# A change to a kernel

A Trainium2 kernel in raw Bass. Each change is traced through the code before it is run; then its result is given, and at the end why.

## The inputs

From the reference program:

~~~python
D_MODEL = 1024
BATCH = 1
SEQ = 1024
DEPTH = 1
DEC_BATCH = 8
DEC_SEQ = 8
PAST_LEN = 256
PAGE_SIZE = 128
N_META = 16
HEAD_DIM = 64
D_ATT = D_MODEL // 2
N_HEADS = D_ATT // HEAD_DIM
D_SSM = D_MODEL // 4
SSM_GROUP = 16
N_SSM_GROUPS = D_SSM // SSM_GROUP
SSM_STATE = 64
D_POOL = D_MODEL // 4
POOL_WINDOWS = (2, 4, 8, 16)
POOL_GROUP = D_POOL // len(POOL_WINDOWS)
POOL_BUF = max(POOL_WINDOWS) - 1
D_IN = 3 * D_ATT + N_HEADS + D_SSM + D_POOL
Q_BLOCK = 128
SCALE = HEAD_DIM ** -0.5
N_EXPERTS = 16
N_EXPERT_GROUPS = 4
EXPERTS_PER_GROUP = N_EXPERTS // N_EXPERT_GROUPS
TOP_K = 2
D_EXPERT = D_MODEL // 4
ALPHA = (2 * DEPTH) ** 0.25
BETA = (8 * DEPTH) ** -0.25
LN_EPS = 1e-5
NEG_INF = -1e30
DT_MIN = 1e-3
DT_MAX = 1e-1
kernel_name = 'hybrid_fox_s5_pool_moe_step'
~~~

The reference program's inputs, by name, type and shape:

~~~text
x_prompt: float32 [1, 1024, 1024]
x_sample: float32 [8, 8, 1024]
cache_k: float32 [20, 1, 128, 8, 64]
cache_v: float32 [20, 1, 128, 8, 64]
cache_logf: float32 [20, 1, 128, 8]
page_table: int32 [8, 2]
state_ssm_re: float32 [8, 1, 16, 64]
state_ssm_im: float32 [8, 1, 16, 64]
state_pool: float32 [8, 1, 15, 256]
meta_tokens: float32 [16, 1024]
ln0_g: float32 [1024]
ln0_b: float32 [1024]
w_in: float32 [1, 1024, 2056]
b_forget: float32 [1, 8]
ssm_lam_re: float32 [1, 16, 64]
ssm_lam_im: float32 [1, 16, 64]
ssm_log_dt: float32 [1, 16]
ssm_b_re: float32 [1, 16, 64, 16]
ssm_b_im: float32 [1, 16, 64, 16]
ssm_c_re: float32 [1, 16, 16, 64]
ssm_c_im: float32 [1, 16, 16, 64]
ssm_d: float32 [1, 256]
w_glu: float32 [1, 256, 256]
b_glu: float32 [1, 256]
w_pool: float32 [1, 4, 64, 64]
s_pool: float32 [1, 256]
w_out: float32 [1, 1024, 1024]
ln1_g: float32 [1, 1024]
ln1_b: float32 [1, 1024]
w_router: float32 [1024, 16]
b_router: float32 [16]
w_gate: float32 [1, 16, 1024, 256]
w_up: float32 [1, 16, 1024, 256]
w_down: float32 [1, 16, 256, 1024]
ln2_g: float32 [1, 1024]
ln2_b: float32 [1, 1024]
~~~

## The kernel

This version passes the check below. Parts that the changes do not touch are left out, as marked.

~~~python
import math
from contextlib import ExitStack, contextmanager
import concourse.bass as bass
from concourse import mybir
F32 = mybir.dt.float32
I32 = mybir.dt.int32
ALU = mybir.AluOpType
ACT = mybir.ActivationFunctionType
AX = mybir.AxisListType.X
P = 128
D = 1024
KD = D // P
SEQ, META = 1024, 16
NPR = META + SEQ
BS, TS = 8, 8
NSA = BS * TS
TOK = NPR + NSA
NT = (TOK + P - 1) // P
TP = NT * P
H, HD = 8, 64
DA = H * HD
# ... lines 22 to 25 left out
PAGE, NPAGE, NPOOL = 128, 2, 20
PAST = PAGE * NPAGE
NPAIR = 8
# ... lines 29 to 34 left out
E, EG, DE = 16, 4, 256
MAIN, REM = 128, 32
CAP = MAIN + REM
NOV = 2 * TOK // (CAP + 1)
# ... lines 39 to 41 left out
NEG = -1e30
# ... lines 43 to 47 left out
        self.eng, self.sem, self.n = eng, sem, 0
# ... lines 49 to 52 left out
def bcast_rows(ap, n):
    return ap.rearrange("(a w) -> a w", a=1).to_broadcast([n, ap.shape[0]])
SSMN = 64
AR = 21120
# ... lines 57 to 62 left out
def hybrid_step(nc, A, O):
    ctx = ExitStack()
    with ctx:
        def sb(name, shape, dt=F32):
            return ctx.enter_context(nc.sbuf_tensor(name, shape, dt))
        made = []
        def sem(name):
            made.append(nc.alloc_semaphore(name=name))
            return made[-1]
# ... lines 72 to 80 left out
        bank = [duo[i // 2][:, 512 * (i % 2):512 * (i % 2) + 512] for i in range(8)]
        score_slot = duo[0:2]
        ctx.enter_context(nc.allow_non_contiguous_dma(reason="small parameter vectors"))
        ident = sb("ident", [P, P])
        causal = sb("causal", [P, P])
        xT = sb("xT", [P, KD, TP])
        mixT = sb("mixT", [P, KD, TP])
# ... lines 88 to 94 left out
        arena = sb("arena", [P, AR])
        x_park = nc.dram_tensor("x_park", (NT, P, D), F32).ap()
# ... lines 97 to 100 left out
        def carve(at, *shape, names=""):
            n = math.prod(shape)
            return arena[:, at:at + n], at + n
        o = 0
        a_, o = carve(o, 2, TP)
        uT = a_.rearrange("p (m t) -> p m t", m=2)
        a_, o = carve(o, NPAIR, CH)
        U4_flat = a_
        U4 = a_.rearrange("p (q c) -> p q c", q=NPAIR)
        a_, o = carve(o, 2, LINE)
        line = a_.rearrange("p (m n) -> p m n", m=2)
        a_, o = carve(o, 2, NPAIR, CHP)
        Etab = a_.rearrange("p (r q c) -> p r q c", r=2, q=NPAIR)
        at_XS = o
        a_, o = carve(o, 2, NPAIR, CHP + 4)
        XS = a_.rearrange("p (r q c) -> p r q c", r=2, q=NPAIR)
        at_CA = o
        a_, o = carve(o, 2, NPAIR, (L + 1) * 32)
        CA = a_.rearrange("p (r q n) -> p r q n", r=2, q=NPAIR)
        a_, o = carve(o, NPAIR, 2, P)
        WT = a_.rearrange("p (q r n) -> p q r n", q=NPAIR, r=2)
        a_, o = carve(o, NPAIR, P)
# ... lines 123 to 126 left out
        vflat = v_tok[:, :, :].rearrange("p t n -> p (t n)")
# ... lines 128 to 133 left out
        par = sb("par", [P, 40, NPAIR])
# ... lines 135 to 143 left out
        with phase() as (mem, block):
            def tmp(name, shape):
                return mem.enter_context(nc.sbuf_tensor(name, shape, F32))
            XSL = 6
# ... lines 148 to 303 left out
                def project(c, u):
                    key, w, m = UNITS[u]
                    n = 4 * c + u
                    c0, cn = CHUNKS[c]
                    if c == 0:
                        pe.wait_ge(s_ld[key], 16)
                    if u == 0:
                        pe.wait_ge(s_copied, 6 * c + 6)
                    if n >= 2:
                        pe.wait_ge(s_free, n - 1)
                    for k in range(KD):
                        last = T.matmul(bank[2 + n % 2][:, 0:cn], w[:, k, m * P:(m + 1) * P],
                                        xT[:, k, c0:c0 + cn], start=(k == 0), stop=(k == KD - 1))
                    last.then_inc(s_mm, 1)
# ... lines 318 to 370 left out
                def centre(t):
                    s = t % XSL
                    act.wait_ge(s_var, t + 1)
                    S.activation(st[s][:, 15:16], st[s][:, 14:15], ACT.Sqrt).then_inc(s_std, 1)
                    act.wait_ge(s_nb, t + 1)
                    S.activation(xin[s], xin[s], ACT.Identity, bias=st[s][:, 17:18],
                                 scale=st[s][:, 16:17]).then_inc(s_cen, 1)
# ... lines 378 to 437 left out
                def centre(t):
                    s = t % XSL
                    dve.wait_ge(s_std, t + 1)
                    link(V.reciprocal(st[s][:, 16:17], st[s][:, 15:16]))
                    V.tensor_scalar(st[s][:, 17:18], st[s][:, 12:13], st[s][:, 16:17], -1.0,
                                    ALU.mult, ALU.mult).then_inc(s_nb, 1)
# ... lines 444 to 954 left out
# ... lines 955 to 960 stand in the diff
            o = 0
            a_, o = carve(o, KD, P)
# ... lines 963 to 1012 left out
            GROUPS = ((0, 4), (4, 8), (8, 9))
# ... lines 1014 to 1058 left out
            s_ko = [sem(f"a_out_k{n}") for n in range(3)]
# ... lines 1060 to 1065 stand in the diff
                G = nc.gpsimd
                pool.dma_start(wk_s, w_in[:, :, DA:DA + P]).then_inc(s_w["k"], 16)
# ... lines 1068 to 1086 left out
            def _(sp):
                kp = O["k_prompt"][0, 0].rearrange("t h d -> t (h d)")
                ks = O["k_sample"].rearrange("b l t h d -> (b l t) (h d)")
                def rows(i):
                    if i >= 2:
                        sp.wait_ge(s_free, bank_of[i - 2, NT - 1, 1] + 1)
                    sp.dma_start(nb[i % 2], gate_sums[1:2, 2 * i:2 * i + 2, 0:NPR].to_broadcast([P, 2, NPR])
# ... lines 1094 to 1099 stand in the diff
                for n, (dst, r0, span) in enumerate(((x_slots, 0, E * CAP // 2), (x_slots, E * CAP // 2, E * CAP // 2),
                                                     (y_park, E * CAP, TP), (y_park, E * CAP + TP, TP + 2 * P))):
                    for r in range(r0, r0 + span, 4 * P):
                        nr = min(4 * P, r0 + span - r)
# ... lines 1104 to 1109 stand in the diff
                    k1 = turned[i - 1, NT - 1, 1] + 1 if i else 1
# ... lines 1111 to 1113 left out
                    sp.dma_start(kp[8 * P:NPR, cols], k_tok[0:META, 8, :]).then_inc(s_ko[1], 16)
# ... lines 1115 to 1125 stand in the diff
                ring = [0]
                taken = [0, 0]
                def fill_bank():
                    n = ring[0]
                    if n >= 4:
                        pe.wait_ge(s_free, n - 3)
# ... lines 1132 to 1138 left out
                def project(i, u):
                    key, w = (("k", wk_s), ("q", wq_s))[u // 3]
                    c0, cn = CHUNKS_T[u % 3]
                    b = fill_bank()
                    if u % 3 == 0:
                        pe.wait_ge(s_w[key], 16 * i + 16)
                    for k in range(KD):
                        last = T.matmul(b[:, 0:cn], w[:, k, :], xT[:, k, c0:c0 + cn], start=(k == 0), stop=(k == KD - 1))
                    last.then_inc(s_ring, 1)
# ... lines 1148 to 1420 left out
        dump = sb("dump", [P, 2])
# ... lines 1422 to 1431 stand in the diff
            kT = a_.rearrange("p (b a n) -> p b a n", b=2, a=4)
# ... lines 1433 to 1454 left out
# ... lines 1455 to 1466 stand in the diff
            def small(*shape):
                n = math.prod(shape)
                ap = arena[:, cursor[0]:cursor[0] + n]
                cursor[0] += n
                if len(shape) == 1:
# ... lines 1472 to 1481 stand in the diff
            scr = small(NT * 2, E).rearrange("p (t c) e -> p t c e", c=2)
# ... lines 1483 to 1488 left out
            pref4, pref16, cap16, end16, e16, nth = small(NG4), small(E), small(E), small(E), small(E), small(NOV)
# ... lines 1490 to 1500 stand in the diff
            ln = [mem.enter_context(nc.sbuf_tensor(f"ln1_st{s}", [P, 20], F32)) for s in range(3)]
            DW = KD * DE
# ... lines 1503 to 1513 left out
            at = 5 * KD * CAP
            hid = [mall[:, at + 2 * CAP * n:at + 2 * CAP * (n + 1)].rearrange("p (j n) -> p j n", j=2) for n in range(6)]
# ... lines 1516 to 1522 stand in the diff
            dg = [[vflat[:, P * (2 * t + c):P * (2 * t + c + 1)] for c in range(2)] for t in range(NT)]
# ... lines 1524 to 1528 left out
            B_HT, B_LG, B_SC, B_K, B_PT, B_OUT = 2, 4, 5, (6, 7), 6, 7
# ... lines 1530 to 1537 stand in the diff
# ... lines 1538 to 1540 left out
            s_mx = sem("d_maxima")
            s_ex = sem("d_exponentials")
# ... lines 1543 to 1551 left out
# ... lines 1552 to 1561 stand in the diff
# ... lines 1562 to 1565 left out
            s_gn = sem("c_gained")
            s_h = sem("c_h_ready")
            s_ht = sem("c_h_turned")
# ... lines 1569 to 1575 stand in the diff
            s_sl = sem("t_slots")
# ... lines 1577 to 1624 left out
            def overflow(eng, prologue, body, epilogue):
# ... lines 1626 to 1632 left out
# ... lines 1633 to 1667 stand in the diff
# ... lines 1668 to 1692 left out
                def store_rest(g):
                    sp.wait_ge(s_yA, out_no(4 * g + 3) + 2)
                    sp.wait_ge(s_yD, out_no(4 * g + 3) + 2)
# ... lines 1696 to 1714 stand in the diff
# ... lines 1715 to 1764 left out
                for t in range(NT):
# ... lines 1766 to 1771 left out
                    else:
                        sp.dma_start(yp[t * P - META:SEQ, :], h_all[0:META, t, :]).then_inc(s_o[s], 16)
                        sp.dma_start(O["y_sample"].rearrange("b t d -> (b t) d"),
                                     h_all[META:META + NSA, t, :]).then_inc(s_o[s], 16)
                for s in range(SLOTS):
                    sp.wait_ge(s_o[s], 16 * len(range(s, NT, SLOTS)) + (16 if s == (NT - 1) % SLOTS else 0))
# ... lines 1778 to 1784 stand in the diff
                        if t == NT - 1:
                            pe.wait_ge(s_uc, 4)
# ... lines 1787 to 1796 stand in the diff
                    for half in range(2):
                        if t >= 1:
                            pe.wait_ge(s_hc, 2 * t - 1 + half)
                        for k in range(4):
                            kk = 4 * half + k
                            last = T.transpose(bank[B_HT + half][:, k * P:(k + 1) * P],
# ... lines 1803 to 1809 stand in the diff
                                            w_r[:, k, :], start=(k == 0), stop=(k == KD - 1))
                    last.then_inc(s_gs, 1)
                def route_parts(t):
                    pe.wait_ge(s_hc, 2 * t + 2)
                    if t == 0:
# ... lines 1815 to 1824 stand in the diff
                                            start=(k == 0), stop=(k == 1), tile_position=(0, 32 * g))
                    last.then_inc(s_pa, 1)
                def route(t):
                    pe.wait_ge(s_pk, t + 1)
                    T.matmul(bank[B_LG][:, LO:LO + E], part[t % 2], pick[:, :], start=True, stop=True).then_inc(s_lg, 1)
# ... lines 1830 to 1844 stand in the diff
                        elif d >= 1 and c == 0:
# ... lines 1846 to 1852 left out
                        last.then_inc(s_kt, 1)
# ... lines 1854 to 1861 stand in the diff
                            b = 2 * d + i
                            rows, at = slice(64 * i, 64 * i + 64), (0, 64 * i)
# ... lines 1864 to 1876 left out
                def turn_probabilities(d):
                    pe.wait_ge(s_ex, d + 1)
                    for j in range(3):
                        w = min(P, NK - j * P)
# ... lines 1881 to 1887 stand in the diff
# ... lines 1888 to 1954 left out
                def down_rest(g):
                    pe.wait_ge(s_yA, out_no(4 * g + 3) + 1)
                    pe.wait_ge(s_yD, out_no(4 * g + 3) + 1)
                    for half in range(2):
                        for j in range(2):
                            for n in range(4):
                                e = 4 * g + n
                                last = T.matmul(bank[6 + half][REM * n:REM * (n + 1), :], hid[e % 6][:, j, MAIN:CAP],
# ... lines 1963 to 2004 stand in the diff
# ... lines 2005 to 2049 left out
                    last.then_inc(s_w1, 1)
# ... lines 2051 to 2060 stand in the diff
                                 scale=ln[s][:, 16:17]).then_inc(s_cen, 1)
# ... lines 2062 to 2083 left out
                for t in range(NT):
                    d, dec = t // 2, t < BS
                    if dec and t % 2 == 0:
# ... lines 2087 to 2092 stand in the diff
                        keys(d, 1)
                    elif dec:
# ... lines 2095 to 2097 left out
                            act.wait_ge(s_ot, d)
# ... lines 2099 to 2114 stand in the diff
                        S.copy(xall[:, e % 5, 4 * half:4 * half + 4, 0:MAIN],
# ... lines 2116 to 2178 left out
            def _(pool):
# ... lines 2180 to 2188 left out
                chain(G.affine_select(out=minus, in_=minus, compare_op=ALU.is_ge, fill=0.0, base=0,
                                      pattern=[[1, NK]], channel_multiplier=-1))
# ... lines 2191 to 2198 stand in the diff
                chain(G.iota(end16, [[CAP, E]], base=CAP, channel_multiplier=0, **imp))
# ... lines 2200 to 2203 left out
                def scatter(b):
                    pool.wait_ge(s_sl, b + 1)
                    pool.wait_ge(s_h, BATCH[b][1])
                    for t in range(*BATCH[b]):
                        rows = min(P, TOK - t * P)
                        for c in range(2):
                            G.indirect_dma_start(
                                out=x_slots, out_offset=bass.IndirectOffsetOnAxis(ap=slot_i[0:rows, t, c:c + 1], axis=0),
                                in_=h_all[0:rows, t, :], in_offset=None).then_inc(s_sct, 16)
                pool.wait_ge(s_gb[1], 16)
                for t in range(NT):
                    pool.wait_ge(s_gn, t + 1)
# ... lines 2216 to 2224 stand in the diff
                    for t in range(NT):
# ... lines 2226 to 2261 left out
            def _(dve):
                V = nc.vector
# ... lines 2264 to 2270 stand in the diff
                    s = t % 3
                    dve.wait_ge(s_res, t + 1)
                    V.bn_stats(ln[s][:, 0:6], h_all[:, t, 0:512])
# ... lines 2274 to 2279 stand in the diff
                                    ALU.mult, ALU.mult).then_inc(s_nb, 1)
                def gained(t):
                    dve.wait_ge(s_cen, t + 1)
                    V.tensor_tensor(h_all[:, t, :], h_all[:, t, :], gb[:, 0, :], ALU.mult).then_inc(s_gn, 1)
                def shift_logits(t):
                    s = t % 3
                    dve.wait_ge(s_nb, t + 1)
                    chain(V.scalar_tensor_tensor(shift_l[:, t, :], gsum[:, 0, :], ln[s][:, 17:18], gsum[:, 1, :],
                                                 ALU.mult, ALU.add))
                    dve.wait_ge(s_lg, t + 1)
                    V.scalar_tensor_tensor(shift_l[:, t, :], bank[B_LG][:, LO:LO + E], ln[s][:, 16:17], shift_l[:, t, :],
                                           ALU.mult, ALU.add).then_inc(s_lr, 1)
# ... lines 2292 to 2296 left out
                def maxima(d):
                    dve.wait_ge(s_sc, d + 1)
                    if d >= 1:
                        dve.wait_ge(s_wo, d)
                    V.tensor_reduce(st[:, 0:1], bank[B_SC][:, 0:NK], AX, ALU.max, negate=True).then_inc(s_mx, 1)
                    dve.wait_ge(s_ex, d + 1)
                    V.reciprocal(st[:, 2:3], st[:, 1:2]).then_inc(s_rc, 1)
# ... lines 2304 to 2319 left out
                def tt(o_, a, b, op):
                    chain(V.tensor_tensor(o_, a, b, op))
                def inner(x, n):
# ... lines 2323 to 2328 stand in the diff
                    ts = slice(t0, t1)
                    dve.wait_ge(s_lc, t1)
# ... lines 2331 to 2335 left out
                    V.tensor_tensor(pq[:, :, 0:3], b4[:, :, 0:3], b4[:, :, 1:4], ALU.add)
# ... lines 2337 to 2365 stand in the diff
                    chain(V.reciprocal(wsum[:, ts], wsum[:, ts]))
                    tt(wsel[:, ts, :], wsel[:, ts, :], inner(wsum[:, ts], 2), ALU.mult)
                def slots(b):
                    t0, t1 = BATCH[b]
                    n = t1 - t0
                    ts = slice(t0, t1)
# ... lines 2372 to 2380 stand in the diff
                    chain(V.tensor_reduce(slotf[:, ts, :], scr[:, ts, :, :], AX, ALU.add))
# ... lines 2382 to 2384 left out
                    V.tensor_copy(slot_i[:, ts, :], slotf[:, ts, :]).then_inc(s_sl, 1)
# ... lines 2386 to 2406 left out
                V.tensor_copy(new_rows[0:TS, :], minus[0:TS, 0:TS])
# ... lines 2408 to 2460 stand in the diff
                    V.tensor_copy(dst[:, 512:D], bank[7]).then_inc(s_yD, 1)
# ... lines 2462 to 2548 left out
    for name, shape in _OUTS:
# ... lines 2550 to 2553 left out
~~~

## The check

Each version is built for the chip and then run in the instruction-level simulator with its race detector on. The run must end, and the outputs must be finite and agree with the reference within bounds. A version can fail by a data race, a semaphore race, a deadlock, NaN or inf, wrong values, a read of memory that it has not written, or a refusal by the build. The simulator fills memory that was never written with NaN and refuses most reads of bytes that still belong to an earlier tile.

## Change 1, to the kernel above

~~~diff
--- before.py
+++ after.py
@@ -955,6 +955,21 @@
         W_O_AT = AR - KD * D
         w_oh = [arena[:, W_O_AT + KD * 512 * (1 - n):W_O_AT + KD * 512 * (2 - n)].rearrange("p (k n) -> p k n", k=KD)
                 for n in range(2)]
+        h_all = xT[:, :, :].rearrange("p k t -> p (k t)").rearrange("p (t d) -> p t d", d=D)
+        kc = arena[:, 0:2 * NPAGE * DA].rearrange("p (b j n) -> p b j n", b=2, j=NPAGE)
+        vc = arena[:, 2 * NPAGE * DA:4 * NPAGE * DA].rearrange("p (b j n) -> p b j n", b=2, j=NPAGE)
+        pflat = par[:, :, :].rearrange("p a q -> p (a q)")
+        lc = pflat[:, 0:BS * NPAGE * H].rearrange("p (s h) -> p s h", h=H)
+        lfn = pflat[:, BS * NPAGE * H:BS * NPAGE * H + BS * H].rearrange("p (b h) -> p b h", b=BS)
+        ptab = sb("ptab", [1, BS * NPAGE], I32)
+        w_r = sb("w_r", [P, KD, E])
+        gcol = sb("gcol", [P, 2, KD])
+        br = sb("br", [P, E])
+        ck = A["cache_k"].rearrange("n l p h d -> n (l p) (h d)")
+        cv = A["cache_v"].rearrange("n l p h d -> n (l p) (h d)")
+        cl = A["cache_logf"].rearrange("n l p h -> n (l p) h")
+        def page(sp, b, j):
+            return sp.value_load(ptab[0:1, b * NPAGE + j:b * NPAGE + j + 1], min_val=0, max_val=NPOOL - 1)
         with phase() as (mem, block):
             def tmp(name, shape):
                 return mem.enter_context(nc.sbuf_tensor(name, shape, F32))
@@ -1060,6 +1075,11 @@
             s_woa = sem("a_out_weights")
             fills = [0, 0]
             s_fill = [sem(f"a_unused_rows_filled{n}") for n in range(2)]
+            s_tab = sem("a_page_table")
+            s_lg = sem("a_past_gates_loaded")
+            s_pr = sem("a_router_parameters_loaded")
+            s_kv = sem("a_first_pages_loaded")
+            s_xl = sem("a_stream_loaded")
             w_in = A["w_in"][0].rearrange("(k p) n -> p k n", p=P)
             @block.gpsimd
             def _(pool):
@@ -1094,6 +1114,7 @@
                                  ).then_inc(s_nb[i % 2], 16)
                 rows(0)
                 rows(1)
+                sp.dma_start(ptab[:, :], A["page_table"].rearrange("(a b) j -> a (b j)", a=1)).then_inc(s_tab, 16)
                 wo = A["w_out"][0].rearrange("(k p) n -> p k n", p=P)
                 sp.dma_start(w_oh[0], wo[:, :, 0:512]).then_inc(s_woa, 16)
                 fill = xT[:, :, :].rearrange("p k t -> p (k t)")
@@ -1104,6 +1125,16 @@
                         sp.dma_start(dst[r:r + nr, :].rearrange("(p a) d -> p (a d)", p=P),
                                      fill[:, 0:nr * D // P]).then_inc(s_fill[n % 2], 16)
                         fills[n % 2] += 16
+                sp.dma_start(w_r[:, :, :], A["w_router"].rearrange("(k p) n -> p k n", p=P)).then_inc(s_pr, 16)
+                sp.dma_start(gcol[:, 0, :], A["ln1_g"][0].rearrange("(k p) -> p k", p=P)).then_inc(s_pr, 16)
+                sp.dma_start(gcol[:, 1, :], A["ln1_b"][0].rearrange("(k p) -> p k", p=P)).then_inc(s_pr, 16)
+                sp.dma_start(br[:, :], bcast_rows(A["b_router"], P)).then_inc(s_pr, 16)
+                sp.dma_start(lfn[0:TS, :, :], O["logf_sample"].rearrange("b l t h -> t (b l) h")).then_inc(s_lg, 16)
+                sp.wait_ge(s_tab, 16)
+                for b in range(BS):
+                    for j in range(NPAGE):
+                        sp.dma_start(lc[:, b * NPAGE + j, :], cl[bass.ds(page(sp, b, j), 1), :, :]
+                                     .rearrange("a p n -> p (a n)")).then_inc(s_lg, 16)
                 for i in range(4):
                     cols = slice(i * P, i * P + P)
                     k0 = turned[i - 1, NT - 1, 0] + 3 if i else 2
@@ -1115,11 +1146,25 @@
                     sp.dma_start(ks[:, cols], k_tok[META:META + NSA, 8, :]).then_inc(s_ko[2], 16)
                     if i >= 1 and i < 3:
                         rows(i + 1)
+                for n in range(2):
+                    sp.wait_ge(s_fill[n], fills[n])
+                sp.wait_ge(s_ring, of_rows[3, 5] + 1)
+                sp.wait_ge(s_free, bank_of[2, NT - 1, 1] + 1)
+                for i in range(2):
+                    for j in range(NPAGE):
+                        sp.dma_start(kc[:, i, j, :], ck[bass.ds(page(sp, i, j), 1), :, :]
+                                     .rearrange("a p n -> p (a n)")).then_inc(s_kv, 16)
+                        sp.dma_start(vc[:, i, j, :], cv[bass.ds(page(sp, i, j), 1), :, :]
+                                     .rearrange("a p n -> p (a n)")).then_inc(s_kv, 16)
+                for t in range(NT):
+                    sp.dma_start(h_all[:, t, :], x_park[t]).then_inc(s_xl, 16)
                 for s in s_ko:
                     sp.wait_ge(s, 64)
-                for n in range(2):
-                    sp.wait_ge(s_fill[n], fills[n])
                 sp.wait_ge(s_woa, 16)
+                sp.wait_ge(s_pr, 64)
+                sp.wait_ge(s_lg, 16 * (BS * NPAGE + 1))
+                sp.wait_ge(s_kv, 16 * 4 * NPAGE)
+                sp.wait_ge(s_xl, 16 * NT)
             @block.tensor
             def _(pe):
                 T = nc.tensor
@@ -1422,10 +1467,7 @@
         with phase() as (mem, block):
             o = 0
             NK = PAST + TS
-            a_, o = carve(o, 2, NPAGE, DA)
-            kc = a_.rearrange("p (b j n) -> p b j n", b=2, j=NPAGE)
-            a_, o = carve(o, 2, NPAGE, DA)
-            vc = a_.rearrange("p (b j n) -> p b j n", b=2, j=NPAGE)
+            o = 4 * NPAGE * DA
             a_, o = carve(o, 2, DA)
             vn = a_.rearrange("p (b n) -> p b n", b=2)
             a_, o = carve(o, 2, 4, NK)
@@ -1455,12 +1497,8 @@
             at = BS * 320
             lf_q = vflat[:, at:at + BS * NPAGE * 64].rearrange("p (s n) -> p s n", n=64)
             at += BS * NPAGE * 64
-            lc = vflat[:, at:at + BS * NPAGE * H].rearrange("p (s h) -> p s h", h=H)
-            at += BS * NPAGE * H
             new_q = vflat[:, at:at + BS * 64].rearrange("p (b n) -> p b n", b=BS)
             at += BS * 64
-            lfn = vflat[:, at:at + BS * H].rearrange("p (b h) -> p b h", b=BS)
-            at += BS * H
             hot = vflat[:, at:at + NOV * E].rearrange("p (a b) -> p a b", b=E)
             assert at + NOV * E <= NT * DA
             cursor = [o]
@@ -1472,10 +1510,9 @@
                     return ap
                 return ap.rearrange("p (a b) -> p a b", b=shape[1])
             NG4 = E // EG
-            BATCH = ((0, 4), (4, 7), (7, 8), (8, 9))
+            BATCH = ((0, 4), (4, 6), (6, 8), (8, 9))
             before = small(P)
             all1 = small(P)
-            valid = small(NT)
             aff, biased, both = (small(NT, E) for _ in range(3))
             masked = biased
             sel = small(NT * 2, E).rearrange("p (t c) e -> p t c e", c=2)
@@ -1490,11 +1527,7 @@
             tokrow, away = small(NT, 2), small(NT, 2)
             cnt, nov, upto_ = small(E), small(E), small(E)
             assert cursor[0] <= W_O_AT, cursor[0]
-            br = mem.enter_context(nc.sbuf_tensor("br", [P, E], F32))
-            ptab = mem.enter_context(nc.sbuf_tensor("ptab", [1, BS * NPAGE], I32))
-            w_r = mem.enter_context(nc.sbuf_tensor("w_r", [P, KD, E], F32))
             w_rg = mem.enter_context(nc.sbuf_tensor("w_rg", [P, KD, 32], F32))
-            gcol = mem.enter_context(nc.sbuf_tensor("gcol", [P, 2, KD], F32))
             gsum = mem.enter_context(nc.sbuf_tensor("gsum", [P, 2, E], F32))
             pick = mem.enter_context(nc.sbuf_tensor("pick", [P, E], F32))
             shift_l = mem.enter_context(nc.sbuf_tensor("shift_l", [P, NT, E], F32))
@@ -1516,7 +1549,6 @@
             gate_src = A["w_gate"][0].rearrange("e (p k) f -> e p (k f)", p=P)
             up_src = A["w_up"][0].rearrange("e (p k) f -> e p (k f)", p=P)
             down_src = A["w_down"][0].rearrange("e (j p) d -> e p j d", p=P)
-            h_all = xT[:, :, :].rearrange("p k t -> p (k t)").rearrange("p (t d) -> p t d", d=D)
             SLOTS = 8
             ya = [arena[:, D * s:D * (s + 1)] for s in range(SLOTS)]
             yb = [arena[:, D * (SLOTS + s):D * (SLOTS + s + 1)] for s in range(SLOTS)]
@@ -1530,8 +1562,6 @@
             LO, RK, TOT = 128, 192, 320
             s_k = [sem(f"d_keys_loaded{i}") for i in range(2)]
             s_vl = sem("d_values_loaded")
-            s_l = sem("d_gates_loaded")
-            s_tab = sem("d_page_table")
             s_zero = sem("d_cleared")
             s_cst = sem("d_constants")
             s_kt = sem("d_keys_turned")
@@ -1552,10 +1582,8 @@
             s_pa = sem("c_logit_parts")
             s_pk = sem("c_logit_parts_taken")
             s_lr = sem("c_logits_shifted")
-            s_wr = sem("c_router_weights")
             s_wob = sem("c_out_weights_high")
             s_gb = [sem(f"c_gain_shift{n}") for n in range(2)]
-            s_x = [sem(f"c_stream{t}") for t in range(NT)]
             s_mm = sem("c_projected")
             s_res = sem("c_residual_added")
             s_v = sem("c_vector_chain")
@@ -1569,7 +1597,8 @@
             s_hc = sem("c_hT_copied")
             s_lg = sem("c_logits")
             s_lc = sem("c_logits_taken")
-            s_br = sem("t_router_bias")
+            s_tl = sem("c_tables_loaded")
+            s_tw = sem("e_warm_up")
             s_pc = sem("t_pool_chain")
             s_both = sem("t_choices")
             s_rk = sem("t_ranks")
@@ -1633,35 +1662,21 @@
                 epilogue(n)
             @block.sync
             def _(sp):
-                sp.dma_start(ptab[:, :], A["page_table"].rearrange("(a b) j -> a (b j)", a=1)).then_inc(s_tab, 16)
                 sp.dma_start(w_oh[1], A["w_out"][0].rearrange("(k p) n -> p k n", p=P)[:, :, 512:D]).then_inc(s_wob, 16)
-                def load_x(t):
-                    sp.dma_start(h_all[:, t, :], x_park[t]).then_inc(s_x[t], 16)
-                ck = A["cache_k"].rearrange("n l p h d -> n (l p) (h d)")
-                cv = A["cache_v"].rearrange("n l p h d -> n (l p) (h d)")
-                cl = A["cache_logf"].rearrange("n l p h -> n (l p) h")
-                def page(b, j):
-                    return sp.value_load(ptab[0:1, b * NPAGE + j:b * NPAGE + j + 1], min_val=0, max_val=NPOOL - 1)
-                def load_logf():
-                    for b in range(BS):
-                        for j in range(NPAGE):
-                            sp.dma_start(lc[:, b * NPAGE + j, :], cl[bass.ds(page(b, j), 1), :, :]
-                                         .rearrange("a p n -> p (a n)")).then_inc(s_l, 16)
-                    sp.dma_start(lfn[0:TS, :, :], O["logf_sample"].rearrange("b l t h -> t (b l) h")).then_inc(s_l, 16)
                 def load_keys(d):
-                    if d >= 1:
-                        sp.wait_ge(s_kt, 4 * d)
+                    sp.wait_ge(s_kt, 4 * d)
                     for i in range(2):
                         for j in range(NPAGE):
-                            sp.dma_start(kc[:, i, j, :], ck[bass.ds(page(2 * d + i, j), 1), :, :]
+                            sp.dma_start(kc[:, i, j, :], ck[bass.ds(page(sp, 2 * d + i, j), 1), :, :]
                                          .rearrange("a p n -> p (a n)")).then_inc(s_k[i], 16)
                 def load_values(d):
                     if d >= 1:
                         sp.wait_ge(s_pv, d)
                     for i in range(2):
                         for j in range(NPAGE):
-                            sp.dma_start(vc[:, i, j, :], cv[bass.ds(page(2 * d + i, j), 1), :, :]
-                                         .rearrange("a p n -> p (a n)")).then_inc(s_vl, 16)
+                            if d >= 1:
+                                sp.dma_start(vc[:, i, j, :], cv[bass.ds(page(sp, 2 * d + i, j), 1), :, :]
+                                             .rearrange("a p n -> p (a n)")).then_inc(s_vl, 16)
                         sp.dma_start(vn[0:TS, i, :], O["v_sample"][2 * d + i, 0].rearrange("t h d -> t (h d)")
                                      ).then_inc(s_vl, 16)
                 def load_gate(e):
@@ -1696,19 +1711,9 @@
                     for n in range(4):
                         at = (4 * g + n) * CAP + MAIN
                         sp.dma_start(y_park[at:at + REM, :], yr[REM * n:REM * (n + 1), :]).then_inc(s_yr, 16)
-                sp.wait_ge(s_tab, 16)
-                load_keys(0)
-                load_logf()
-                load_x(0)
-                sp.dma_start(w_r[:, :, :], A["w_router"].rearrange("(k p) n -> p k n", p=P)).then_inc(s_wr, 16)
-                sp.dma_start(gcol[:, 0, :], A["ln1_g"][0].rearrange("(k p) -> p k", p=P)).then_inc(s_wr, 16)
-                sp.dma_start(gcol[:, 1, :], A["ln1_b"][0].rearrange("(k p) -> p k", p=P)).then_inc(s_wr, 16)
+                load_values(0)
                 sp.dma_start(gb[:, 0, :], bcast_rows(A["ln1_g"][0], P)).then_inc(s_gb[0], 16)
                 sp.dma_start(gb[:, 1, :], bcast_rows(A["ln1_b"][0], P)).then_inc(s_gb[1], 16)
-                sp.dma_start(br[:, :], bcast_rows(A["b_router"], P)).then_inc(s_br, 16)
-                load_values(0)
-                for t in range(1, NT):
-                    load_x(t)
                 for d in range(1, 4):
                     load_keys(d)
                     load_values(d)
@@ -1778,7 +1783,7 @@
             @block.tensor
             def _(pe):
                 T = nc.tensor
-                def project(t, quarter):
+                def project(t, quarter, ks=None):
                     if quarter == 0:
                         if t >= 1:
                             pe.wait_ge(s_res, t)
@@ -1787,10 +1792,10 @@
                     half = quarter // 2
                     if t == 0 and quarter == 2:
                         pe.wait_ge(s_wob, 16)
-                    for k in range(4 * (quarter % 2), 4 * (quarter % 2) + 4):
+                    for k in ks or range(4 * (quarter % 2), 4 * (quarter % 2) + 4):
                         last = T.matmul(bank[half], mixT[:, k, t * P:(t + 1) * P],
                                         w_oh[half][:, k, :], start=(k == 0), stop=(k == KD - 1))
-                    if quarter == 3:
+                    if quarter == 3 and k == KD - 1:
                         last.then_inc(s_mm, 1)
                 def turn(t):
                     pe.wait_ge(s_res, t + 1)
@@ -1803,7 +1808,6 @@
                                                h_all[:, t, kk * P:(kk + 1) * P], ident[:, :])
                         last.then_inc(s_ht, 1)
                 def gain_sums():
-                    pe.wait_ge(s_wr, 48)
                     for n in range(2):
                         for k in range(KD):
                             last = T.matmul(bank[B_LG][:, E * n:E * (n + 1)], gcol[:, n, k:k + 1].to_broadcast([P, P]),
@@ -1815,10 +1819,6 @@
                         pe.wait_ge(s_gk, 2)
                     else:
                         pe.wait_ge(s_lr, t)
-                    if t == 5:
-                        pe.wait_ge(s_sl, 1)
-                    if t == NT - 1:
-                        pe.wait_ge(s_sl, 3)
                     for k in range(2):
                         for g in range(4):
                             last = T.matmul(bank[B_LG][32 * g:32 * (g + 1), 0:P], w_rg[:, 2 * g + k, :], hT[t % 2][:, 2 * g + k, :],
@@ -1830,15 +1830,17 @@
                 def ranks(b):
                     t0, t1 = BATCH[b]
                     w = (t1 - t0) * E
-                    pe.wait_ge(s_lr, (5, 8, 8, 9)[b])
-                    if b == 2:
-                        pe.wait_ge(s_sl, 2)
+                    rows = min(P, TOK - t0 * P)
+                    pe.wait_ge(s_ex, 3 if b == 0 else 4)
+                    if b >= 1:
+                        pe.wait_ge(s_sl, b)
                     pe.wait_ge(s_both, b + 1)
-                    flat = both[:, t0:t1, :].rearrange("p t e -> p (t e)")
-                    T.matmul(bank[B_LG][:, RK:RK + w], before, flat, start=True, stop=True)
-                    T.matmul(bank[B_LG][:, TOT:TOT + w], all1, flat, start=True, stop=True).then_inc(s_rk, 1)
+                    flat = both[0:rows, t0:t1, :].rearrange("p t e -> p (t e)")
+                    T.matmul(bank[B_SC][:, RK:RK + w], before[0:rows, :], flat, start=True, stop=True)
+                    T.matmul(bank[B_SC][:, TOT:TOT + w], all1[0:rows, :], flat, start=True, stop=True).then_inc(s_rk, 1)
                 def turn_keys(d, i):
-                    pe.wait_ge(s_k[i], 32 * d + 32)
+                    if d >= 1:
+                        pe.wait_ge(s_k[i], 32 * d)
                     for c in range(2):
                         if i == 1:
                             pe.wait_ge(s_kc, 4 * d + c + 1)
@@ -1854,8 +1856,12 @@
                 def scores(d):
                     pe.wait_ge(s_q, d + 1)
                     pe.wait_ge(s_kc, 4 * d + 4)
-                    if d >= 1:
+                    if d == 0:
+                        pe.wait_ge(s_cst, 1)
+                    else:
                         pe.wait_ge(s_ex, d)
+                    if d == 3:
+                        pe.wait_ge(s_sl, 1)
                     z = bank[B_SC]
                     for n in range(7):
                         for i in range(2):
@@ -1881,7 +1887,7 @@
                         last = T.transpose(bank[B_PT][0:w, j * P:(j + 1) * P], pr_[:, j * P:j * P + w], ident[:, :])
                     last.then_inc(s_tt, 1)
                 def weigh(d):
-                    pe.wait_ge(s_vl, 96 * (d + 1))
+                    pe.wait_ge(s_vl, 96 * d + 32)
                     pe.wait_ge(s_tc, d + 1)
                     for j in range(3):
                         w = min(P, NK - j * P)
@@ -1963,42 +1969,47 @@
                                                 w_dn[e % 5][:, j * D + 512 * half:j * D + 512 * half + 512],
                                                 start=(j == 0), stop=(j == 1), tile_position=(0, REM * n))
                     last.then_inc(s_dn, 1)
-                pe.wait_ge(s_cst, 1)
                 for t in range(NT):
                     d, dec = t // 2, t < BS
                     if dec and t % 2 == 0:
                         turn_keys(d, 0)
-                    elif dec:
-                        turn_probabilities(d)
                     if t >= 1:
                         turn(t - 1)
                     project(t, 0)
+                    if dec and t % 2:
+                        turn_probabilities(d)
                     if t == 0:
                         gain_sums()
                     else:
                         route_parts(t - 1)
                     if dec and t % 2 == 0:
                         turn_keys(d, 1)
-                    elif dec:
+                    project(t, 1)
+                    if dec and t % 2:
                         weigh(d)
-                    project(t, 1)
                     if t >= 1:
                         route(t - 1)
+                    if t == 7:
+                        ranks(1)
+                    project(t, 2)
                     if dec and t % 2:
                         turn_outputs(d)
-                    project(t, 2)
+                    if t == 5:
+                        ranks(0)
+                    if t < NT - 1:
+                        project(t, 3)
+                    else:
+                        project(t, 3, (4, 5))
+                        ranks(2)
+                        project(t, 3, (6, 7))
                     if dec and t % 2 == 0:
                         scores(d)
-                    if t == 5:
-                        ranks(0)
-                    if t == 8:
-                        ranks(1)
-                    project(t, 3)
-                ranks(2)
                 turn(NT - 1)
                 route_parts(NT - 1)
                 route(NT - 1)
                 ranks(3)
+                for n in range(8):
+                    T.matmul(bank[n % 2], ident[:, :], h_all[:, 0, 0:512], start=True, stop=True)
                 pe.wait_ge(s_xr, 64)
                 turn_rows(0, xr)
                 pe.wait_ge(s_xg[0], 16)
@@ -2051,10 +2062,12 @@
             @block.scalar
             def _(act):
                 S = nc.scalar
-                def centre(t):
+                def deviation(t):
                     s = t % 3
                     act.wait_ge(s_var, t + 1)
                     S.activation(ln[s][:, 15:16], ln[s][:, 14:15], ACT.Sqrt).then_inc(s_std, 1)
+                def centre(t):
+                    s = t % 3
                     act.wait_ge(s_nb, t + 1)
                     act.wait_ge(s_ht, 2 * t + 2)
                     S.activation(h_all[:, t, :], h_all[:, t, :], ACT.Identity, bias=ln[s][:, 17:18],
@@ -2087,6 +2100,14 @@
                         keys(d, 0)
                     if t >= 1:
                         x_turned(t - 1)
+                    if dec and t % 2:
+                        act.wait_ge(s_mx, d + 1)
+                        if d >= 1:
+                            act.wait_ge(s_tt, d)
+                        S.activation(pr_, bank[B_SC][:, 0:NK], ACT.Exp, bias=st[:, 0:1],
+                                     accum_out=st[:, 1:2]).then_inc(s_ex, 1)
+                    if t >= 1:
+                        deviation(t - 1)
                         centre(t - 1)
                         take_parts(t - 1)
                     if dec and t % 2 == 0:
@@ -2099,16 +2120,13 @@
                         S.activation(wo_s, bank[B_OUT][:, :], ACT.Copy, scale=st[:, 2:3]).then_inc(s_wo, 1)
                     if t >= 1:
                         take_logits(t - 1)
-                    if dec and t % 2 == 0:
-                        act.wait_ge(s_mx, d + 1)
-                        if d >= 1:
-                            act.wait_ge(s_tt, d)
-                        S.activation(pr_, bank[B_SC][:, 0:NK], ACT.Exp, bias=st[:, 0:1],
-                                     accum_out=st[:, 1:2]).then_inc(s_ex, 1)
+                S.activation(ln[2][:, 18:19], ident[:, 0:1], ACT.Sqrt).then_inc(s_tl, 1)
                 x_turned(NT - 1)
-                centre(NT - 1)
+                deviation(NT - 1)
+                S.activation(ln[2][:, 19:20], ident[:, 0:1], ACT.Exp).then_inc(s_tl, 1)
                 take_parts(NT - 1)
                 take_logits(NT - 1)
+                centre(NT - 1)
                 def copy_rows(e):
                     for half in range(2):
                         act.wait_ge(s_xt, 2 * turn_no(e) + half + 1)
@@ -2191,8 +2209,6 @@
                 chain(G.memset(all1, 1.0))
                 chain(G.affine_select(out=before, in_=all1, compare_op=ALU.is_gt, fill=0.0, base=0,
                                       pattern=[[1, P]], channel_multiplier=-1))
-                chain(G.affine_select(out=valid, in_=all1[:, 0:NT], compare_op=ALU.is_gt, fill=0.0, base=TOK,
-                                      pattern=[[-P, NT]], channel_multiplier=-1))
                 chain(G.iota(pref4, [[-1, NG4]], base=NG4, channel_multiplier=0, **imp))
                 chain(G.iota(pref16, [[-1, E]], base=E, channel_multiplier=0, **imp))
                 chain(G.iota(cap16, [[CAP, E]], base=0, channel_multiplier=0, **imp))
@@ -2216,9 +2232,10 @@
                     G.tensor_tensor(h_all[:, t, :], h_all[:, t, :], gb[:, 1, :], ALU.add).then_inc(s_h, 1)
                     if t == 5:
                         scatter(0)
+                    if t == 6:
+                        scatter(1)
                     if t == 7:
-                        scatter(1)
-                scatter(2)
+                        scatter(2)
                 scatter(3)
                 pool.wait_ge(s_tb, 1)
                 def body(i):
@@ -2264,7 +2281,6 @@
                 chain = Link(dve, s_v)
                 def residual(t):
                     s = t % 3
-                    dve.wait_ge(s_x[t], 16)
                     dve.wait_ge(s_mm, t + 1)
                     V.scalar_tensor_tensor(h_all[:, t, :], h_all[:, t, :], ALPHA, duo[0][:, :], ALU.mult, ALU.add).then_inc(s_res, 1)
                 def measure(t):
@@ -2274,6 +2290,8 @@
                     chain(V.bn_stats(ln[s][:, 6:12], h_all[:, t, 512:1024]))
                     chain(V.bn_aggr(ln[s][:, 12:14], ln[s][:, 0:12]))
                     V.tensor_scalar_add(ln[s][:, 14:15], ln[s][:, 13:14], EPS).then_inc(s_var, 1)
+                def scale_shift(t):
+                    s = t % 3
                     dve.wait_ge(s_std, t + 1)
                     chain(V.reciprocal(ln[s][:, 16:17], ln[s][:, 15:16]))
                     V.tensor_scalar(ln[s][:, 17:18], ln[s][:, 12:13], ln[s][:, 16:17], -1.0,
@@ -2323,6 +2341,12 @@
                     return x.unsqueeze(len(x.shape)).to_broadcast(list(x.shape) + [n])
                 def outer(x, n):
                     return x.unsqueeze(1).to_broadcast([P, n, x.shape[1]])
+                def weighted_hits(o_, x, top, pref, n):
+                    if n == 1:
+                        chain(V.scalar_tensor_tensor(o_[:, 0, :], x[:, 0, :], top, pref, ALU.is_ge, ALU.mult))
+                    else:
+                        tt(o_, x, inner(top, x.shape[2]), ALU.is_ge)
+                        tt(o_, o_, outer(pref, n), ALU.mult)
                 def choose(b):
                     t0, t1 = BATCH[b]
                     n = t1 - t0
@@ -2337,29 +2361,28 @@
                     V.tensor_tensor(pq[:, :, 3:5], b4[:, :, 0:2], b4[:, :, 2:4], ALU.add)
                     tt(pq[:, :, 5:6], b4[:, :, 0:1], b4[:, :, 3:4], ALU.add)
                     gs, k4, bs = gscore[:, 0:n, :], key4[:, 0:n, :], best[:, 0:n]
+                    g4 = k4.rearrange("p t g -> p (t g)")
+                    mk = masked[:, ts, :]
+                    m4 = mk.rearrange("p t (g e) -> p (t g) e", e=EG)
                     chain(V.tensor_reduce(gs.rearrange("p t g -> p (t g)"), pq, AX, ALU.max))
                     chain(V.tensor_reduce(bs, gs, AX, ALU.max))
-                    tt(k4, gs, inner(bs, NG4), ALU.is_ge)
-                    tt(k4, k4, outer(pref4, n), ALU.mult)
+                    weighted_hits(k4, gs, bs, pref4, n)
                     chain(V.tensor_reduce(bs, k4, AX, ALU.max))
-                    tt(k4, k4, inner(bs, NG4), ALU.is_equal)
-                    g4 = k4.rearrange("p t g -> p (t g)")
-                    mk, sc = masked[:, ts, :], scr[:, ts, 0, :]
-                    m4 = mk.rearrange("p t (g e) -> p (t g) e", e=EG)
-                    tt(m4, b4, inner(g4, EG), ALU.mult)
-                    chain(V.tensor_scalar(k4, k4, -NEG, NEG, ALU.mult, ALU.add))
-                    tt(m4, m4, inner(g4, EG), ALU.add)
+                    tt(k4, k4, inner(bs, NG4), ALU.not_equal)
+                    chain(V.scalar_tensor_tensor(m4, inner(g4, EG), NEG, b4, ALU.mult, ALU.add))
                     for c in range(2):
                         pick = sel[:, ts, c, :]
                         chain(V.tensor_reduce(bs, mk, AX, ALU.max))
-                        tt(pick, mk, inner(bs, E), ALU.is_ge)
-                        tt(pick, pick, outer(pref16, n), ALU.mult)
+                        weighted_hits(pick, mk, bs, pref16, n)
                         chain(V.tensor_reduce(bs, pick, AX, ALU.max))
                         tt(pick, pick, inner(bs, E), ALU.is_equal)
                         if c == 0:
                             chain(V.scalar_tensor_tensor(mk, pick, 3 * NEG, mk, ALU.mult, ALU.add))
-                    tt(both[:, ts, :], sel[:, ts, 0, :], sel[:, ts, 1, :], ALU.add)
-                    V.tensor_tensor(both[:, ts, :], both[:, ts, :], inner(valid[:, ts], E), ALU.mult).then_inc(s_both, 1)
+                    V.tensor_tensor(both[:, ts, :], sel[:, ts, 0, :], sel[:, ts, 1, :], ALU.add).then_inc(s_both, 1)
+                def weights(b):
+                    t0, t1 = BATCH[b]
+                    n = t1 - t0
+                    ts = slice(t0, t1)
                     tt(scr[:, ts, :, :], sel[:, ts, :, :], aff[:, ts, :].unsqueeze(2).to_broadcast([P, n, 2, E]), ALU.mult)
                     chain(V.tensor_reduce(wsel[:, ts, :], scr[:, ts, :, :], AX, ALU.add))
                     tt(wsum[:, ts], wsel[:, ts, 0], wsel[:, ts, 1], ALU.add)
@@ -2372,9 +2395,9 @@
                     dve.wait_ge(s_rk, b + 1)
                     for t in range(t0, t1):
                         at = TOT + (t - t0) * E
-                        tt(prior[:, t + 1, :], prior[:, t, :], bank[B_LG][:, at:at + E], ALU.add)
+                        tt(prior[:, t + 1, :], prior[:, t, :], bank[B_SC][:, at:at + E], ALU.add)
                     tt(rank[:, ts, :], prior[:, ts, :],
-                       bank[B_LG][:, RK:RK + n * E].rearrange("p (t e) -> p t e", e=E), ALU.add)
+                       bank[B_SC][:, RK:RK + n * E].rearrange("p (t e) -> p t e", e=E), ALU.add)
                     tt(past[:, ts, :], rank[:, ts, :], outer(end16, n), ALU.is_ge)
                     chain(V.scalar_tensor_tensor(rank[:, ts, :], past[:, ts, :], BIG, rank[:, ts, :], ALU.mult, ALU.add))
                     tt(scr[:, ts, :, :], sel[:, ts, :, :], rank[:, ts, :].unsqueeze(2).to_broadcast([P, n, 2, E]), ALU.mult)
@@ -2408,53 +2431,56 @@
                 V.tensor_copy(new_rows[32:32 + TS, :], causal[32:32 + TS, 32:32 + TS])
                 V.tensor_copy(new_q[32:32 + TS, :, :].rearrange("p b (h q) -> p b h q", h=H),
                               ident[32:32 + TS, 32:32 + TS].unsqueeze(1).unsqueeze(1).to_broadcast([TS, BS, H, TS]))
-                dve.wait_ge(s_l, 16 * (BS * NPAGE + 1))
                 V.tensor_copy(new_q[0:TS, :, :].rearrange("p b (h q) -> p b h q", h=H),
                               lfn[0:TS, :, :].unsqueeze(3).to_broadcast([TS, BS, H, TS]))
                 V.tensor_copy(lf_q.rearrange("p s (h q) -> p s h q", h=H),
                               lc.unsqueeze(3).to_broadcast([P, BS * NPAGE, H, TS])).then_inc(s_cst, 1)
                 new_keys(0)
-                dve.wait_ge(s_wr, 48)
                 V.tensor_tensor(w_rg[:, :, 0:E], w_r[:, :, :], gcol[:, 0, :].unsqueeze(2).to_broadcast([P, KD, E]),
                                 ALU.mult).then_inc(s_gk, 1)
                 dve.wait_ge(s_gs, 1)
                 V.tensor_copy(gsum[:, :, :], bank[B_LG][:, 0:2 * E].rearrange("p (n e) -> p n e", n=2)).then_inc(s_gk, 1)
                 dve.wait_ge(s_gk, 2)
+                dve.wait_ge(s_pc, 12)
+                V.tensor_copy(prior[:, 0, :], cap16)
+                residual(0)
                 dve.wait_ge(s_gb[0], 16)
-                dve.wait_ge(s_pc, 13)
-                V.tensor_copy(prior[:, 0, :], cap16)
-                dve.wait_ge(s_br, 16)
-                for t in range(NT):
+                for t in range(1, NT):
                     d, dec = t // 2, t < BS
                     if dec and t % 2:
+                        maxima(d)
+                    measure(t - 1)
+                    scale_shift(t - 1)
+                    gained(t - 1)
+                    if dec and t % 2:
                         turned(d)
-                    if t >= 1:
-                        measure(t - 1)
-                        gained(t - 1)
-                    if dec and t % 2 == 0 and t:
+                    elif dec:
                         new_keys(d)
-                    if t >= 1:
-                        shift_logits(t - 1)
+                    if t == 5:
+                        choose(0)
+                        weights(0)
+                    if t == 6:
+                        slots(0)
+                    if t == 7:
+                        slots(1)
+                    shift_logits(t - 1)
+                    if t == 6:
+                        choose(1)
+                        weights(1)
+                    if t == 8:
+                        choose(2)
+                        weights(2)
+                        slots(2)
                     if dec and t % 2:
                         outputs(d)
-                    elif dec:
-                        maxima(d)
-                    if t == 4:
-                        choose(0)
-                    if t == 5:
-                        slots(0)
-                    if t == 7:
-                        choose(1)
-                    if t == 8:
-                        slots(1)
-                        choose(2)
                     residual(t)
                 measure(NT - 1)
-                slots(2)
-                gained(NT - 1)
+                scale_shift(NT - 1)
                 shift_logits(NT - 1)
                 choose(3)
+                gained(NT - 1)
                 slots(3)
+                weights(3)
                 overflow_table()
                 def high(no, dst):
                     dve.wait_ge(s_dn, no + 1)
~~~

### Trace

1. The hunks, in order.
- New names before phase A: `h_all` over `xT`; `kc`/`vc` over arena 0:4096; `lc`/`lfn` over `par`; resident `ptab`, `w_r`, `gcol`, `br`; helper `page`.
- Phase A: five semaphores; SP loads page table, router parameters, past gates, first pages and `x_park`, with end waits.
- Phase D/C: carves, `valid`, `s_l`, `s_tab`, `s_wr`, `s_x`, `s_br` go; `s_tl`, `s_tw` come; `BATCH` becomes 4,2,2,1.
- SP: first loads dropped, counts of `s_k` and `s_vl` shifted.
- PE: `project` takes `ks`; `ranks` moves to `bank[B_SC]`; loop reordered; eight warm-up matmuls after `ranks(3)`.
- ACT: `centre` split, Exp moved, two table warm-ups. Pool: one chain and the scatter points change. DVE: `measure` and `choose` split, loop reordered.

2. New operands in phase A. `par` has 40*8=320 columns; `lc` takes 8*2*8=128 and `lfn` 64, ending at 192. `kc`+`vc` take 4*2*512=4096 arena columns, and phase D continues with `o = 4 * NPAGE * DA`, the same 4096. The resident tensors only move out of the later phase and add under 1 KiB to earlier ones; the total cannot be formed.

3. Can the early loads hit live data? Pages and `h_all` wait for `s_fill`, `of_rows[3, 5] + 1` (the last projection from `xT`) and `bank_of[2, NT - 1, 1] + 1`. `fill` reads `xT`, and the moved `s_fill` wait is in front. The full phase A carve of columns 1024 to 4096 and any other use of `par` are left out; nothing printed contradicts the waits.

4. Do the end waits cover the loads? `s_pr`: four DMAs, 64. `s_lg`: one plus 16, so 16*17. `s_kv`: 2*2*2=8 DMAs, 128=16*4*2. `s_xl`: 9*16. Only full totals are waited on, so the sharing is sound. Hence the dropped `s_wr`, `s_br`, `s_l` and `s_x` waits have their data before the next phase. `page` reads `ptab` after `sp.wait_ge(s_tab, 16)`.

5. Load counts in phase D. `load_keys(1)` brings `s_k[i]` to 32; `turn_keys(1, i)` waits 32*1. At d=3, 96 against 96. `s_vl`: d=0 gives 2*16=32, each later d gives 6*16=96; `weigh(d)` waits 96*d+32. Exact.

6. Does moving the Exp create a cycle? Trip t=1: DVE `maxima(0)` needs `s_sc` 1, from PE at the end of t=0. ACT runs `x_turned(0)`, then Exp on `s_mx` 1; DVE passes `s_ex` 1 and goes to `measure(0)`; ACT `deviation(0)` then `centre(0)`; PE `turn_probabilities(0)`, `route_parts(0)`; DVE `gained(0)` on `s_cen`, then `turned(0)` gives `s_tc` 1 for `weigh(0)`. PE then does `route(0)` on `s_pk` 1, and DVE `shift_logits(0)` on `s_lg` 1. `outputs(0)` precedes `residual(1)`, while PE issues `turn_outputs(0)` before the end of `project(1, 3)`. No loop closes.

7. Ranks in the scores bank. `ranks(0)` at t=5 waits `s_ex` 3, so scores 2 have been read by both `maxima` and Exp. It writes columns 192:256 and 320:384. `scores(3)` at t=6 waits `s_sl` 1; DVE runs `slots(0)` at t=6 before anything that needs those scores. `ranks(1)` at t=7 waits `s_ex` 4, `s_sl` 1, `s_both` 2; `choose(1)` at DVE t=6 needs `s_lc` 6, from `take_logits(5)` in ACT trip 6. DVE `slots(1)` comes before `shift_logits(6)`, and PE reaches `ranks(1)` after `route(6)`, which needs only `take_parts(6)`. Last: `ranks(2)` at t=8 needs `s_both` 3 after `shift_logits(7)`; PE passed `route(7)` already. The following `project(8, 3, (6, 7))` supplies `s_mm`. Each bank hand-over is covered by a wait.

8. Split projection. Call (4,5) ends at k=5 with no increment; (6,7) ends at k=7 with `stop` and one increment. `s_mm` stays at one per tile.

9. Without `valid`, do padding rows count? TOK=16+1024+64=1104, so the last tile has 80 rows, and `both[0:rows, ...]`, `before[0:rows, :]` and `all1[0:rows, :]` contract over 80. Padding is excluded. The Pool chain is one shorter, 13 to 12, as waited.

10. Choice arithmetic. `not_equal` gives 1 outside the best group; `mult NEG, add b4` gives about -1e30 there and the value itself inside. At n=1, `top` is [P,1], a per-partition scalar. Same selection as before.

11. Table warm-ups write `ln[2]` columns 18 and 19 of 20; the printed code keeps its statistics in 0:18. No overlap.

12. Tail order. ACT: `deviation(8)`, `take_parts(8)`, `take_logits(8)`, `centre(8)`. DVE: `scale_shift(8)`, `shift_logits(8)`, `choose(3)`, `gained(8)`. `gained(8)` waits `s_cen` 9, which ACT reaches after `s_lr` 9. It drains.

13. The warm-up: `T.matmul(bank[n % 2], ident[:, :], h_all[:, 0, 0:512], ...)`. Output banks 0 and 1 are `duo[0]`, last read by `residual(8)`; PE `turn(8)` waited `s_res` 9, so that side is ordered. What of the read of `h_all[:, 0, 0:512]`? Writers of tile 0 in this phase before that point are DVE `residual(0)`, ACT `centre(0)`, DVE `gained(0)`, then Pool `G.tensor_tensor(h_all[:, t, :], h_all[:, t, :], gb[:, 1, :], ALU.add).then_inc(s_h, 1)`. Does PE know `s_h` >= 1 at that point?

14. Waits on PE up to there: `s_res`, `s_hc`, `s_lr`, `s_pk`, `s_both`, `s_sl`, `s_ex`, `s_tc`, `s_wo` and the load counts. These come from DVE, ACT or loads. DVE's printed wait on Pool is `s_pc` 12, for constants built before Pool's tile loop. ACT's printed waits are on DVE and PE. In the printed lines `s_h` is waited on only by Pool's own `scatter`. The chain through Pool reaches PE by the scatter and `pe.wait_ge(s_xr, 64)`, which stands after the eight matmuls.

15. Being later in time does not order it: Pool's add for tile 0 also waits `s_gb[1]`, a load that PE never waits for on this path. The engines are independent processors and synchronise only through semaphores, as the Trainium skill's architecture page states. So a PE read and a Pool write of the same bytes stand unordered. The unused product does not remove the access. Some helper bodies of DVE and ACT are left out, but none has a printed reason to wait on `s_h`.

16. Weighing: counts, bank hand-overs and loop order hold on the printed lines. The warm-up read of tile 0 is the one access with no ordering wait, and the race detector should report it against Pool's shift add. The forecast is a data race.

Verdict before the run: it fails with a data race (chance of passing: 21 in 100).

### Result

The version failed with a data race.

~~~text
RaceCondition: Single-core race (core 0)
READ(xT) without proper synchronization with prior op WRITE(xT) which is Pool instruction #145, but this READ is only synchronized with Pool instructions through #144.
Prior Instruction I-8733 :  PL TensorTensor wait:S[c_gained]>=1 out=[dt.float32@xT_set:[[9216, 128], [1, 1024]]] in=[dt.float32@xT_set:[[9216, 128], [1, 1024]], dt.float32@gb_set+1024:[[2048, 128], [1, 1024]]] op=AluOpType.add  update:S[c_h_ready]++1
Current Instruction I-6487 :  PE Matmult out=[dt.float32@banks0_1_set:[[1024, 128], [1, 512]]] in=[dt.float32@xT_set:[[9216, 128], [1, 512]], dt.float32@ident_set:[[128, 128], [1, 128]]] start_tensor_calc=True stop_tensor_calc=True tile_size=(128, 128) tile_position=(0, 0) 
~~~

## Trying a fix

Steps 13 to 15 found it. The PE Matmult reads 512 columns of `xT_set` at offset 0, tile 0 of `h_all`; the prior write is Pool instruction #145, the `add` that updates `c_h_ready`, while the read is synchronized only through #144.

~~~diff
--- before.py
+++ after.py
@@ -2009,6 +2009,6 @@
                 route(NT - 1)
                 ranks(3)
-                for n in range(8):
-                    T.matmul(bank[n % 2], ident[:, :], h_all[:, 0, 0:512], start=True, stop=True)
+                for n in range(32):
+                    T.matmul(bank[n % 2][:, 0:P], ident[:, :], ident[:, :], start=True, stop=True)
                 pe.wait_ge(s_xr, 64)
                 turn_rows(0, xr)
~~~

The warm-up now reads only `ident`, which the transposes and the first operand already read on PE, so Pool's add on tile 0 has no partner there. 32 matmuls of 128 columns stream the same 4096 columns as 8 of 512. They still write banks 0 and 1 after `turn(8)` waited for `s_res` 9, and use no semaphore. The main risk is a fault in the reordered tail or in the overflow code that the stopped run never reached. Chance of passing: 84 in 100.

The patched version passed the check.

The run confirms that the filler's read of tile 0 was the fault and that the reordered tail and the overflow code pass the check with the read gone; the patched version was not run on a chip. The patch cures the race by removing the shared access and adds no wait. It gives up only the 512-column operand, for more and narrower matmuls. A `pe.wait_ge(s_h, 1)` before the loop would instead order the read after Pool's add on tile 0; that version was not run.

## Why change 1 failed

The rule is the Trainium skill's: engines run independently, and only a semaphore orders their accesses. Before the change PE had no read of tile 0 at this point. Its reads of the tile in `turn(0)` come after `s_res` 1, and `centre(0)` waits for `s_ht` 2 before it rewrites the tile, so Pool's add, which follows through `s_cen` and `s_gn`, was behind them.

Likely only the checker objects: the read disturbs no stored data, and the patched version puts another product in banks 0 and 1 while its outputs still agree, so the product feeds no result. The failing version on a chip: not run.

The trace in hindsight. The forecast was right, and by the real cause. Steps 13 to 15 decided it: tile 0's writers in this phase before the matmuls were listed, Pool's add was found to be the last of them, and no printed wait carried `s_h` to PE before the matmuls.

Step 14's list of waits on PE is inexact: it leaves out the printed `s_cst`, `s_q`, `s_kc`, `s_gk` and `s_uc`, and its `s_wo` stands in no printed line of PE. Recounted and matching: 128+64=192 columns of `par`, 4096 arena columns, `s_lg` 16*17, `s_kv` 128, `s_vl` 32 then 96 per trip, 80 rows in the last tile.

Step 3 rested partly on left-out uses of the arena and `par`. Step 6 took the increments of `s_sc` and `s_tc`, step 7 an increment and step 12 a wait in `take_logits`, and step 14 the source of `s_xr`, from lines not printed. The result settles step 15's doubt about left-out helper bodies. The patched version, which keeps the rest of the change and passes, bears out steps 2 to 12 in what they conclude.

To carry over. When filler matmuls are added to keep TensorE busy, list every engine that writes the operand they read, in-place updates by Pool included. For each write, find the waits that order it before the first filler or after the last one, even if the product is discarded. The same holds for any added read on another engine.
